# A change to a kernel

A Trainium2 kernel in Tile. Each change is traced through the code before it is run; then its result is given, and at the end why.

## The inputs

From the reference program:

~~~python
D_MODEL = 2048
BATCH = 1
SEQ = 256
DEPTH = 2
N_MIXERS = 2
N_CONV_LAYERS = (DEPTH + N_MIXERS - 1) // N_MIXERS
N_ATTN_LAYERS = DEPTH // N_MIXERS
CONV_WIDTH = 31
DIFF_HEADS = 8
DIFF_HEAD_DIM = D_MODEL // (2 * DIFF_HEADS)
DIFF_V_DIM = 2 * DIFF_HEAD_DIM
D_FF = 4 * D_MODEL
ROPE_THETA = 10000.0
Q_BLOCK = 128
DEEPNORM_ALPHA = (2.0 * DEPTH) ** 0.25
DEEPNORM_BETA = (8.0 * DEPTH) ** -0.25
LN_EPS = 1e-5
RMS_EPS = 1e-5
LAMBDA_PARAM_STD = 0.1
MAX_POS_OFFSET = 1024
kernel_name = "hybrid_conformer_conv_diff_attn_deepnorm_adaln"
~~~

The reference program's inputs, by name, type and shape:

~~~text
x: float32 [1, 256, 2048]
c: float32 [1, 2048]
positions: int32 [1, 256]
ada_w: float32 [2, 2048, 12288]
ada_b: float32 [2, 12288]
ln_mix_g: float32 [2, 2048]
ln_mix_b: float32 [2, 2048]
ln_ffn_g: float32 [2, 2048]
ln_ffn_b: float32 [2, 2048]
conv_pw1_w: float32 [1, 2048, 4096]
conv_pw1_b: float32 [1, 4096]
conv_dw_w: float32 [1, 31, 2048]
conv_dw_b: float32 [1, 2048]
conv_ln_g: float32 [1, 2048]
conv_ln_b: float32 [1, 2048]
conv_pw2_w: float32 [1, 2048, 2048]
conv_pw2_b: float32 [1, 2048]
attn_qkv_w: float32 [1, 2048, 6144]
attn_lq1: float32 [1, 128]
attn_lk1: float32 [1, 128]
attn_lq2: float32 [1, 128]
attn_lk2: float32 [1, 128]
attn_subln_g: float32 [1, 256]
attn_o_w: float32 [1, 2048, 2048]
mlp_w1: float32 [2, 2048, 8192]
mlp_b1: float32 [2, 8192]
mlp_w2: float32 [2, 8192, 2048]
mlp_b2: float32 [2, 2048]
~~~

## The kernel

This version passes the check below. Parts that the changes do not touch are left out, as marked.

~~~python
import math
from contextlib import ExitStack
import numpy as np
import concourse.bass as bass
import concourse.tile as tile
from concourse import mybir
from concourse._compat import with_exitstack
from concourse.masks import make_identity
F32 = mybir.dt.float32
F32R = mybir.dt.float32r
I32 = mybir.dt.int32
AF = mybir.ActivationFunctionType
# ... lines 13 to 15 left out
P = 128
D = 2048
S = 256
NT = S // P
KC = D // P
DFF = 4 * D
NG = 512
CW = 31
# ... lines 24 to 35 stand in the diff
AHEAD = 4
POOL_LO = (3,)
U_WAIT = 2
# ... lines 39 to 44 left out
GF_USE = (2,0,1,1)
ACT_B = (0, 2)
ACT_Q = (0,2)
# ... lines 48 to 61 stand in the diff
RMS_EPS = 1e-5
LAMBDA_INIT = 0.8 - 0.6 * math.exp(-0.3 * 1)
NEG = -1e30
SH_M, SC_M, G_M, SH_F, SC_F, G_F = range(6)
# ... lines 66 to 72 left out
def trunk(
    ctx: ExitStack,
    tc: tile.TileContext,
    x, c, positions, ada_w, ada_b, ln_mix_g, ln_mix_b, ln_ffn_g, ln_ffn_b,
    conv_pw1_w, conv_pw1_b, conv_dw_w, conv_dw_b, conv_ln_g, conv_ln_b,
    conv_pw2_w, conv_pw2_b, attn_qkv_w, attn_lq1, attn_lk1, attn_lq2, attn_lk2,
    attn_subln_g, attn_o_w, mlp_w1, mlp_b1, mlp_w2, mlp_b2, inv_freq, out,
):
    nc = tc.nc
    const = ctx.enter_context(tc.tile_pool(name="const", bufs=1))
    big = ctx.enter_context(tc.tile_pool(name="big", bufs=1))
    wraw = ctx.enter_context(tc.tile_pool(name="wraw", bufs=N_RAW))
    wsp = ctx.enter_context(tc.tile_pool(name="wsp", bufs=N_SP))
    work = ctx.enter_context(tc.tile_pool(name="work", bufs=2))
    small = ctx.enter_context(tc.tile_pool(name="small", bufs=2))
    dram = ctx.enter_context(tc.tile_pool(name="dram", bufs=2, space=bass.MemoryType.DRAM))
    early = ExitStack()
    araw = early.enter_context(tc.tile_pool(name="araw", bufs=2))
    econv = early.enter_context(tc.tile_pool(name="econv", bufs=1))
# ... lines 92 to 95 left out
    def tp_tile(name):
        return ps_tp[0].tile([P, 512], F32, tag="tp", name=name)
    def mm_bank(name):
        return ps_mm.tile([P, NG], F32, tag="mm", name=name)
    ident = const.tile([P, P], F32, name="ident")
    make_identity(nc, ident)
    ones = const.tile([P, P], F32, name="ones")
# ... lines 103 to 106 left out
        nc.gpsimd.tensor_tensor(dst, src, neg_half.broadcast_to([P, n]), op=ALU.pow)
    def load_rows(rows_list, name, queue=None):
        rt = work.tile([P, P], F32, tag="S", name=f"rows_{name}", bufs=3)
        o = 0
        for r in rows_list:
            (queue or nc.scalar).dma_start(rt[o:o + r.shape[0], :], r)
            o += r.shape[0]
        return rt[:o, :]
    def as_cols(rt, name):
        n = rt.shape[0]
        pt = tp_tile(f"pt_{name}")
# ... lines 118 to 123 left out
    c_rows = load_rows([vec_rows(c[0])], "c", nc.sync)
    adab0_rows = load_rows([vec_rows(ada_b[0])], "adab0")
    vtok = big.tile([P, NT, D], F32, tag="uTl", name="vtok")
# ... lines 127 to 139 stand in the diff
    nc.vector.tensor_tensor(cond, cond, cT, op=ALU.mult)
    condr = const.tile([P, KC, 32], F32, tag="early1", name="condr")
    nc.vector.tensor_copy(condr, cond.unsqueeze(2).broadcast_to([P, KC, 32]))
    z = big.tile([P, NT, D], F32, name="z")
    ticks, put_off, trailing = [0], [], []
    def defer(n, fn):
        put_off.append((ticks[0] + n, fn))
    def tick(n=1):
        ticks[0] += n
        due = [f for d, f in put_off if d <= ticks[0]]
        put_off[:] = [(d, f) for d, f in put_off if d > ticks[0]]
        for f in due:
            f()
        flush()
    def flush():
        while trailing:
            trailing.pop(0)()
    adab = []
# ... lines 158 to 190 stand in the diff
                nc.tensor.matmul(pt[:, f:f + 1], lhsT=st["acc"][:, f * P:(f + 1) * P], rhs=ones[:, 0:1],
                                 start=True, stop=True)
            nc.vector.tensor_tensor(m[:, f0:f0 + nf], pt[:, :nf], adab[i][:, v * KC + f0:v * KC + f0 + nf],
                                    op=ALU.add)
            if f0 + nf == KC:
                mods[(i, v)] = m
        def row(kc):
            wv = st[kc // per]
            if kc == 0 and w > NG:
                pool, tag = ((econv, "acc0") if f0 == 0 else (work, "bc_gb"))
                st["acc"] = pool.tile([P, 2 * NG], F32, tag=tag, name=f"aacc_{i}_{v}_{f0}", bufs=1)
            elif kc == 0:
                st["acc"] = work.tile([P, NG], F32, tag="C", name=f"aacc_{i}_{v}_{f0}")[:, :w]
            if kc == 0:
                nc.vector.tensor_scalar(st["acc"], wv[:, 0, :], cond[:, 0:1], None, ALU.mult)
            else:
                nc.vector.scalar_tensor_tensor(st["acc"], wv[:, kc % per, :], cond[:, kc:kc + 1],
                                               st["acc"], ALU.mult, ALU.add)
        def step(a):
            if a not in st:
                st[a] = load(a)
            for kc in range(a * per, (a + 1) * per):
                row(kc)
            if kc == KC - 1:
                defer(DVE_WAIT, finish)
        loads = [lambda a=a: st.update({a: load(a)}) for a in range(KC // per)]
        if first:
            return loads, [[lambda kc=kc: row(kc) for kc in range(a * per, (a + 1) * per)]
                           for a in range(KC // per)], finish
# ... lines 220 to 226 stand in the diff
                nc.tensor.transpose(out=pt[:, f * P:(f + 1) * P], in_=st["rows"][:, f * P:(f + 1) * P],
                                    identity=ident)
            mf = m[:, f0:f0 + nf]
            nc.vector.tensor_reduce(mf, pt[:, :w].rearrange("p (f r) -> p f r", f=nf)[:, :, 0::32], axis=AX.X,
                                    op=ALU.add)
            nc.vector.tensor_tensor(mf, mf, adab[i][:, v * KC + f0:v * KC + f0 + nf], op=ALU.add)
            if f0 + nf == KC:
                mods[(i, v)] = m
        def step(a):
            wv = st.pop(a, None)
            if wv is None:
                wv = load(a)
            if a == 0:
                st["ps"] = ps_ada.tile([P, NG], F32, tag="ada", name=f"aps_{i}_{v}_{f0}")[:, :w]
            for kc in range(a * per, (a + 1) * per):
                r = 32 * (kc % 4)
                nc.tensor.matmul(st["ps"][r:r + 32, :], lhsT=condr[:, kc, :], rhs=wv[:, kc % per, :],
                                 start=(kc < 4), stop=(kc >= KC - 4))
            if kc == KC - 1:
                st["rows"] = work.tile([P, NG], F32, tag="A", name=f"arow_{i}_{v}_{f0}")[:, :w]
                nc.scalar.copy(st["rows"], st["ps"])
                if not first:
                    defer(2, finish)
        steps = [lambda a=a: step(a) for a in range(KC // per)]
        if first:
            return [lambda a=a: st.update({a: load(a)}) for a in range(KC // per)], steps, finish
        if apart:
            return [lambda a=a: st.update({a: load(a)}) for a in range(KC // per)], steps
        return steps
    def ada_steps(i, v, q0=0, m=None):
        st = {}
        c0, nr = q0 * NG, 32 * (4 - q0)
        def step(kc):
            w = wraw.tile([P, 2048], F32, tag="raw", name=f"adaw_{i}_{v}_{kc}")[:, c0:]
# ... lines 261 to 267 left out
            if kc == KC - 1:
                st["m"] = m or mod_tile(i, v)
                def sums():
                    ps = tp_tile(f"adps_{i}_{v}")
                    for q in range(q0, 4):
                        nc.tensor.matmul(ps[32 * (q - q0):32 * (q - q0) + 32, :], lhsT=ones[:, 0:32],
                                         rhs=st["acc"][:, q * NG - c0:(q + 1) * NG - c0], start=True, stop=True)
                    rows = work.tile([P, NG], F32, tag="bc_b2", name=f"adrow_{i}_{v}", bufs=1)
                    nc.scalar.copy(rows[:nr, :], ps[:nr, :])
                    defer(COL_WAIT, lambda: columns(rows))
                def columns(rows):
                    pt = tp_tile(f"adpt_{i}_{v}")
# ... lines 280 to 283 left out
                        nc.vector.tensor_tensor(st["m"][:, 4 * q:4 * q + 4],
                                                pt.rearrange("p (j n) -> p j n", j=4)[:, :, 32 * (q - q0)],
                                                adab[i][:, v * KC + 4 * q:v * KC + 4 * q + 4], op=ALU.add)
# ... lines 287 to 307 stand in the diff
    for iv in [(1, SC_M), (1, SH_M), (1, G_M), (1, SC_F), (1, SH_F), (1, G_F)]:
        ada_q.extend(ada_steps(*iv))
    def pump_ada(n):
# ... lines 311 to 327 stand in the diff
        hi = big.tile([P, KC, S], F32R, tag=tag + "h", name=name + "_hi")
        lo = big.tile([P, KC, S], F32R, tag=tag + "l", name=name + "_lo")
        return hi, lo
    def put_split(pair, c0, n, s0, ns, src, eng=None, trail=False):
# ... lines 332 to 334 left out
        nc.scalar.copy(h, src)
        def low():
            (eng or nc.vector).tensor_tensor(l, src, h.bitcast(F32), op=ALU.subtract)
        if trail:
            trailing.append(low)
        else:
            low()
    def to_featT(src, pair, mul, add, name, c2s):
        pts = {}
        for c2 in c2s:
            pts[c2] = tp_tile(f"{name}_t{c2}")
            for j in range(2):
                cc = 2 * c2 + j
                for t in range(NT):
                    nc.tensor.transpose(out=pts[c2][:, j * S + t * P: j * S + (t + 1) * P],
                                        in_=src[:, t, cc * P:(cc + 1) * P], identity=ident)
        def rest():
            for c2, pt in pts.items():
                h32 = work.tile([P, 2, S], F32, tag="B", name=f"{name}_h{c2}")
                for j in range(2):
                    cc = 2 * c2 + j
                    if j == 0:
                        nc.vector.tensor_scalar(h32[:, j, :], pt[:, j * S:(j + 1) * S],
                                                mul[:, cc:cc + 1], add[:, cc:cc + 1], ALU.mult, ALU.add)
                    else:
                        nc.scalar.activation(h32[:, j, :], pt[:, j * S:(j + 1) * S], AF.Identity,
                                             scale=mul[:, cc:cc + 1], bias=add[:, cc:cc + 1])
                put_split(pair, 2 * c2, 2, 0, S, h32)
        return rest
# ... lines 364 to 383 left out
    def load_raw(src, name):
        raw = wraw.tile([P, 2048], F32, tag="raw", name=f"w_{name}")
# ... lines 386 to 405 left out
    def mm_parts(pss, pair, parts, kc0, first, last):
        hi, lo = pair
        for a, (wh, wl) in enumerate(parts):
            kc = kc0 + a
            for t in range(NT):
                xh = hi[:, kc, t * P:(t + 1) * P]
                xl = lo[:, kc, t * P:(t + 1) * P]
                nc.tensor.matmul(pss[t], lhsT=xh, rhs=wh, start=(kc == first), stop=False)
                nc.tensor.matmul(pss[t], lhsT=xh, rhs=wl, start=False, stop=False)
                nc.tensor.matmul(pss[t], lhsT=xl, rhs=wh, start=False, stop=(kc == last))
    jobs, halves, split = [], [], []
    def add_group(key, pair, srcs, lead=False, tail=False, pump=None, start=None, pre_t=None, on_t=None,
# ... lines 418 to 423 left out
        per = srcs[0].shape[1]
        for blk in blocks:
            if only is not None and blk[0] not in only:
                continue
            first = blk[0] == 0
# ... lines 429 to 436 left out
    def fetch(n):
        while len(split) < min(n, len(halves)):
            name, src, q, pump, eng = halves[len(split)]
            if q == 0:
                raws["raw"] = wraw.tile([P, 2048], F32, tag="raw", name=f"w_{name}")
# ... lines 442 to 447 left out
            per = src.shape[1] // 2
# ... lines 449 to 453 left out
    def run_jobs():
        banks, h = {}, 0
        for n, job in enumerate(jobs):
# ... lines 457 to 460 left out
            key, nk = job["key"], job["nk"]
            if job["kc0"] == 0:
                banks[key] = [mm_bank(f"{key}_ps{t}") for t in range(NT)]
            pss = banks[key]
            def half(j, t):
                steps = []
# ... lines 467 to 491 left out
            else:
                fetch(h + 4)
                tail = []
                for t in range(NT):
                    if job["between"]:
                        job["between"](GF_USE[2 * t])
                    for j in range(4):
# ... lines 499 to 502 left out
                        steps = half(j, [t])
                        if steps and t == 0:
                            tail = steps[0]() or []
                            nxt = jobs[n + 1] if n + 1 < len(jobs) else None
# ... lines 507 to 529 left out
    def wtiles(w2d, k0, nk, n0, width=NG):
# ... lines 531 to 547 left out
    def normalise(src, t, mv, rs, nb, js=range(4), on_act=False):
# ... lines 549 to 554 left out
    def gate_bcast(m, name):
        if late:
            gb = late["pool"].tile([P, D], F32, tag="gb", name=name)
        else:
            gb = ux[:, :D]
        pt = tp_tile(f"{name}_p")
        nc.tensor.transpose(out=pt[:KC, :P], in_=m, identity=ident)
        rows = work.tile([P, P], F32, tag="S", name=f"{name}_r", bufs=3)[:KC, :]
        nc.scalar.copy(rows, pt[:KC, :P])
        mem = dram.tile([KC, P], F32, tag="gate", name=f"{name}_d")
        nc.sync.dma_start(mem, rows)
        nc.sync.dma_start(gb, mem.rearrange("k p -> (k p)").partition_broadcast(P))
        return gb
    def bc_row(row, name, bt=None):
        if bt is None:
            bt = work.tile([P, NG], F32, tag="bc_b2", name=name, bufs=1)
# ... lines 571 to 576 left out
            gbr = work.tile([P, 2, NG], F32, tag="bc_gb", name=f"{name}_gb{q}", bufs=1)
# ... lines 578 to 587 left out
    def base_bias(gb, b2, name, step, b_row=None):
# ... lines 589 to 592 left out
                gbr = work.tile([P, 2, NG], F32, tag="bc_gb", name=f"{name}_br{q}", bufs=1)
# ... lines 594 to 601 left out
        for q in range(1, 4):
            defer(step * q, lambda q=q: quarter(q))
    def add_gated(ps, gb, t, q, name):
        sl = slice(q * NG, (q + 1) * NG)
        tmp = work.tile([P, NG], F32, tag="C", name=name)
        nc.vector.tensor_tensor(tmp, ps, gb[:, sl], op=ALU.mult)
        nc.vector.tensor_tensor(z[:, t, sl], z[:, t, sl], tmp, op=ALU.add)
    def stats_tile(name):
        return [small.tile([P, 4, 6], F32, tag=f"st{t}", name=f"{name}_st{t}") for t in range(NT)]
    def h_scalars(g, b, sc, sh, scale, name):
        mul = small.tile([P, KC], F32, tag="hmul", name=f"{name}_mul", bufs=2)
        add = small.tile([P, KC], F32, tag="hadd", name=f"{name}_add", bufs=2)
        if g is None:
            nc.vector.tensor_scalar(mul, sc, 1.0, None, ALU.add)
            return mul, sh
        s1 = small.tile([P, KC], F32, tag="hs1", name=f"{name}_s1", bufs=2)
        nc.vector.tensor_scalar(s1, sc, 1.0, None, ALU.add)
        nc.vector.scalar_tensor_tensor(mul, g, 1.0 / scale, s1, ALU.mult, ALU.mult)
        nc.vector.tensor_tensor(add, b, s1, op=ALU.mult)
        nc.vector.tensor_tensor(add, add, sh, op=ALU.add)
# ... lines 622 to 647 stand in the diff
                op=ALU.mult)
            cs[j]["dg", n].append(w)
    def conv_products(j, n):
        cs[j]["ps", n] = ps = tp_tile(f"cv_{j}_{n}")
# ... lines 652 to 658 stand in the diff
        nc.scalar.activation(cs[j]["v", n], cs[j]["ps", n][:, :S], AF.Identity,
                             bias=cv["dwb"][:, 2 * j + n:2 * j + n + 1])
    def conv_tok(j, n):
        ch = 2 * j + n
        pt = tp_tile(f"vt_{ch}")
        for t in range(NT):
            nc.tensor.transpose(out=pt[:, t * P:(t + 1) * P], in_=cs[j]["v", n][:, t * P:(t + 1) * P],
                                identity=ident)
        nc.scalar.copy(vtok[:, :, ch * P:(ch + 1) * P], pt[:, :S].rearrange("p (t n) -> p t n", t=NT))
    def conv_stats(j, n):
# ... lines 669 to 689 stand in the diff
                nc.tensor.transpose(out=pa[:, o:o + P], in_=ut[t][:, cc * P:(cc + 1) * P], identity=ident)
                nc.tensor.transpose(out=pg[:, o:o + P], in_=ut[t][:, 256 + cc * P:256 + (cc + 1) * P],
                                    identity=ident)
        nc.vector.memset(u[:, :, 0:PAD], 0.0)
        nc.vector.memset(u[:, :, UW - 1:], 0.0)
        for cc in range(2):
            ch = 2 * j + cc
            sg = work.tile([P, S], F32, tag="S", name=f"sg_{j}_{cc}", bufs=3)
            nc.scalar.activation(sg, pg[:, cc * S:(cc + 1) * S], AF.Sigmoid,
                                 bias=cv["pw1b"][:, KC + ch:KC + ch + 1], scale=1.0)
            nc.vector.scalar_tensor_tensor(u[:, cc, PAD:PAD + S], pa[:, cc * S:(cc + 1) * S],
                                           cv["pw1b"][:, ch:ch + 1], sg, ALU.add, ALU.mult)
# ... lines 702 to 709 stand in the diff
    def conv_vectors():
        convc = as_cols(small_rows["conv"], "conv")
        cv.update(pw1b=convc[:, 0:32], dwb=convc[:, 32:48], clng=convc[:, 48:64], clnb=convc[:, 64:80])
    def tap_columns():
        nc.gpsimd.memset(wct, 0.0)
        pt = tp_tile("wct_p")
# ... lines 716 to 720 left out
        for b in range(4):
            for r in range(4):
                n4 = (CW - r + 3) // 4
                dst = wcv[32 * r:32 * r + 32, :, :n4, :, b]
                src = ptv[32 * b:32 * b + 32, :, r::4, :]
                if b:
                    nc.scalar.copy(dst, src)
# ... lines 728 to 730 left out
    def other_vectors(n):
        if n == 0:
            adab.append(as_cols(small_rows["adab1"], "adab1"))
        elif n == 1:
            cv.update(lnc=as_cols(small_rows["ln"], "ln"))
        elif n == 2:
            cv.update(b1c=as_cols(small_rows["b1"], "b1"))
        else:
            cv.update(subg=as_cols(small_rows["subg"], "subg"))
            nc.vector.tensor_scalar(cv["subg"], cv["subg"], 1.0 - LAMBDA_INIT, None, ALU.mult)
# ... lines 741 to 745 left out
    ada_load, ada_step, ada_end = [], [], []
    for f0, nf in SLICES:
        sc = ada_slice_dve_steps(0, SC_M, f0, nf, m_sc)
        sh = ada_slice_steps(0, SH_M, f0, nf, m_sh, True)
        for a in range(len(sc[0])):
# ... lines 751 to 762 stand in the diff
            name, src = w_src[n_w[0]]
            w_raw.append((load_raw(src, name), name))
            n_w[0] += 1
    def split_half():
        if w_raw:
            raw, name = w_raw[0]
            q = n_w[1]
            w_parts.append(split_raw(raw[q], f"{name}_{q}"))
            n_w[1] = 1 - q
            if q:
                w_raw.pop(0)
                load_w()
    later = []
    def pending():
        fns = later[:]
        later.clear()
        for f in fns:
            f()
    def ada_pair(s):
        rows, sh_step = ada_step[s].pop(0)
        n = len(rows) // 2
        for f in rows[:n]:
            f()
        sh_step()
        def rest():
            for f in rows[n:]:
                f()
            for _ in range(2):
                if ada_load:
                    ada_load.pop(0)()
        later.append(rest)
    def alpha_x(q):
        sl = slice(q * NG, (q + 1) * NG)
# ... lines 796 to 821 stand in the diff
    while ada_step[0]:
        ada_pair(0)
        pending()
# ... lines 825 to 866 stand in the diff
        rows = work.tile([P, NG], F32, tag="bc_b2", name="pw2b", bufs=1)[0:4]
        with tc.issue_after(raws["dma"].ins):
            nc.sync.dma_start(rows, conv_pw2_b[0].rearrange("(q n) -> q n", n=NG))
        hl = work.tile([P, 2, NG], F32R, tag="X", name="pw2b_hl", bufs=3)[0:4]
        nc.scalar.copy(hl[:, 0, :], rows)
        nc.vector.tensor_tensor(hl[:, 1, :], rows, hl[:, 0, :].bitcast(F32), op=ALU.subtract)
        one = small.tile([4, 4], F32R, tag="one4", name="one4", bufs=1)
        nc.scalar.copy(one, ident[0:4, 0:4])
        bias0.update(hl=hl, one=one)
# ... lines 876 to 958 stand in the diff
    for t in range(NT):
        nc.vector.bn_aggr(mv[:, t, :], vst[t])
    nc.vector.tensor_scalar(rs, mv[:, :, 1], LN_EPS, None, ALU.add)
    inv_sqrt(rs, rs, NT)
    nc.vector.scalar_tensor_tensor(nb, mv[:, :, 0], -1.0, rs, ALU.mult, ALU.mult)
    for q in range(4):
# ... lines 965 to 970 stand in the diff
        y = work.tile([P, 2, S], F32, tag="B", name=f"swy_{c2}")
        for j in range(2):
            cc = 2 * c2 + j
            for t in range(NT):
                nc.tensor.transpose(out=pt[:, j * S + t * P: j * S + (t + 1) * P],
                                    in_=vtok[:, t, cc * P:(cc + 1) * P], identity=ident)
        for j in range(2):
            cc = 2 * c2 + j
            nc.scalar.activation(y[:, j, :], pt[:, j * S:(j + 1) * S], AF.Silu,
                                 scale=cv["clng"][:, cc:cc + 1], bias=cv["clnb"][:, cc:cc + 1])
        put_split(oT, 2 * c2, 2, 0, S, y)
    for c2 in range(3):
        swish(c2)
    fill(FILL[3])
    for c2 in range(3, 8):
        defer(max(1, c2 - 3), lambda c2=c2: swish(c2))
# ... lines 987 to 996 left out
    def out_proj(pair, w2d, gate, name, pump, at_end, start=None, hold=False, on_pool=((),) * 4, bias=None):
# ... lines 998 to 1005 left out
        def add(q, **kw):
            add_group(f"{name}_{q}", pair, wtiles(w2d, 0, KC, q * NG), tail=(q == 3), pump=pump,
                      start=start if q == 0 else None, on_t=on_t(q), on_pool=on_pool[q],
                      bias=bias and bias(q), **kw)
        for q in range(4):
            if not hold:
                add(q)
            elif q < 2:
# ... lines 1014 to 1018 left out
            add(3)
    n_t2 = [0]
# ... lines 1021 to 1030 stand in the diff
    def ada_between(n):
        for _ in range(n):
            if gf_use:
                gf_use.pop(0)()
# ... lines 1035 to 1037 left out
    out_proj(lambda: oT, conv_pw2_w[0], gate0, "pw2", pump_t2, lambda st, t: ln_t(st, t, ALPHA, "lnm0"),
# ... lines 1039 to 1041 left out
    def mlp(i, ln_g, ln_b, gcol, bcol, pump, at_end, start=None, mid=None):
        gate, sc, cur = {}, {}, {}
        st = stats_tile(f"mlp{i}")
        def begin():
            if start is not None:
                start()
            cur["hT"] = hT_pair("hT", f"hm{i}")
# ... lines 1049 to 1054 left out
        def start_gate():
            need((i, G_F))
            gate["gb"] = gate_bcast(mods[(i, G_F)], f"gbm{i}")
            base_bias(gate["gb"], mlp_b2[i], f"basem{i}", 5, ln_b)
# ... lines 1059 to 1067 left out
        for q in range(4):
            for g in range(4):
                n0 = q * D + g * NG
                def on_t1(t, ps, q=q, g=g, n0=n0):
                    us = work.tile([P, NG], F32, tag="A", name=f"us_{i}_{q}_{g}_{t}")
                    nc.scalar.copy(us, ps)
                    uT = cur["uT"]
                    def rest():
# ... lines 1076 to 1080 left out
                        f0 = i * 64 + n0 // P
                        nc.vector.tensor_tensor(r, pt.rearrange("p (a n) -> p a n", a=4),
                                                cv["b1c"][:, f0:f0 + 4].unsqueeze(2).broadcast_to([P, 4, P]), op=ALU.add)
# ... lines 1084 to 1086 left out
                first = q == 0 and g == 0
                add_group(f"w1_{i}_{q}_{g}", lambda: cur["hT"], wtiles(mlp_w1[i], 0, KC, n0), pump=pump, lead=first,
                          start=(lambda q=q: begin_q(q)) if g == 0 else None,
                          pre_t=pre_t if first else None, on_t=on_t1, prep=prep if first else None,
                          between=ada_between if first and i == 0 else None)
            for n in range(4):
                def on_t2(t, ps, q=q, n=n):
                    add_gated(ps, gate["gb"], t, n, f"w2g_{i}_{q}_{n}_{t}")
                    if q == 3:
                        nc.vector.bn_stats(st[t][:, n, :], z[:, t, n * NG:(n + 1) * NG])
                        if n == 3:
                            return at_end(st, t)
                add_group(f"w2_{i}_{q}_{n}", lambda: cur["uT"], wtiles(mlp_w2[i], q * KC, KC, n * NG), pump=pump,
# ... lines 1100 to 1107 stand in the diff
    def close_early():
        ada_between(4)
        early.close()
        ps_tp[0] = ctx.enter_context(tc.tile_pool(name="ps_tp2", bufs=4, space=PSUM))
        late["pool"] = ctx.enter_context(tc.tile_pool(name="late", bufs=1))
    n_ada0 = 7 * KC
    tiles_done = [0]
    def pump_slow():
# ... lines 1116 to 1123 left out
        while late and ada_q and n_ada0 - len(ada_q) < int(want + 1e-6):
# ... lines 1125 to 1127 left out
    at = {}
    def attn_tables():
# ... lines 1130 to 1137 left out
        at.update(cos=rope[:, 0], sinP=rope[:, 1], sinN=rope[:, 2])
# ... lines 1139 to 1141 left out
            ang = work.tile([P, 64], F32, tag="S", name=f"ang{t}{which}", bufs=3)
            nc.vector.tensor_scalar(ang, ivf, posf[:, t:t + 1], None, ALU.mult)
            kk = work.tile([P, 64], F32, tag="S", name=f"kk{t}_{which}", bufs=3)
# ... lines 1145 to 1147 left out
            rr = work.tile([P, 64], F32, tag="S", name=f"rr{t}_{which}", bufs=3)
# ... lines 1149 to 1158 left out
        lrow = work.tile([P, 4, HD], F32, tag="bc_gb", name="lrow", bufs=1)[0:1]
# ... lines 1160 to 1165 left out
        at["lam"] = const.tile([P, 1], F32, name="lam")
        def lam_sums():
            lpr = work.tile([P, 2, HD], F32, tag="S", name="lpr", bufs=3)[0:1]
# ... lines 1169 to 1178 left out
        at["mask"] = const.tile([P, 2 * P], F32, name="mask")
        nc.gpsimd.memset(at["mask"], 0.0)
        nc.gpsimd.affine_select(out=at["mask"], in_=at["mask"], pattern=[[-1, 2 * P]], compare_op=ALU.is_ge,
                                fill=NEG, base=P, channel_multiplier=1)
        steps = [positions_f]
# ... lines 1184 to 1207 left out
            p1 = work.tile([P, 4, P], F32, tag="A", name=f"rp1_{nm}{g}{t}")
# ... lines 1209 to 1222 left out
                    kv[nm] = work.tile([P, 4, S], F32, tag="X", name=f"{nm}T_{g}", bufs=3)
# ... lines 1224 to 1273 left out
            on = work.tile([P, 256], F32, tag="S", name=f"{nm}_on", bufs=3)
# ... lines 1275 to 1283 left out
            o32 = work.tile([P, 2, P], F32, tag="bc_gb", name=f"{nm}_o32", bufs=1)
# ... lines 1285 to 1288 left out
                nc.vector.tensor_scalar(o32[:, e, :], po[:, e * P:(e + 1) * P], cv["subg"][:, e:e + 1],
                                        None, ALU.mult)
            put_split(sc1["oT"], (2 * g + hh) * 2, 2, qb * P, P, o32, trail=True)
        return s1, s1b, s2, s3, s4
    plan = {False: ((4, 8, 12, 16), (5, 9, 13, 17), (7, 11, 15, 19), (10, 14, 18, 22), (13, 17, 21, 25)),
# ... lines 1294 to 1316 left out
    def last_ln(st, t):
        if t == 0:
            fin["gb"] = big.tile([P, 2, D], F32, tag="hTh", name="fin")
# ... lines 1320 to 1351 left out
def kernel(**inputs):
# ... lines 1353 to 1359 left out
    for name in _INS + ["inv_freq"]:
        a = np.ascontiguousarray(inputs[name])
        arrays[f"in_{name}_dram"] = a
        args.append(nc.dram_tensor(f"in_{name}_dram", a.shape, mybir.dt.from_np(a.dtype),
                                   kind="ExternalInput").ap())
    args.append(nc.dram_tensor("out_dram", (1, S, D), F32, kind="ExternalOutput").ap())
# ... lines 1366 to 1369 left out
~~~

## The check

Each version is built for the chip and then run in the instruction-level simulator with its race detector on. The run must end, and the outputs must be finite and agree with the reference within bounds. A version can fail by a data race, a semaphore race, a deadlock, NaN or inf, wrong values, a read of memory that it has not written, or a refusal by the build. The simulator fills memory that was never written with NaN and refuses most reads of bytes that still belong to an earlier tile. Tile gives a tile its slot at its first write; tiles of one tag take their slots in the order in which the code first writes them, while other ready work may be reordered; a deadlock over slots is found when the kernel is built. The race detector takes semaphore waits and drains, with what follows from them, as order. Queue order serves between TensorE's matmuls and transposes, except in the row-tile case below; on another engine it does not order a compute instruction's write after an earlier compute instruction's read, whatever the distance. It also counts as data races, when nothing orders them, two engines on one PSUM bank and 32-partition quadrant, reads included; two matmuls from different row tiles of one tiling mode into one bank and quadrant; and two Pool instructions in which different Q7 cores both read or both write the same 16 partitions, the cores being counted from each operand's start partition. A wait on an engine's compute instruction covers its earlier compute instructions. Most reads of SBUF or PSUM bytes last written under another tensor's name are refused, padding included.

## Change 1, to the kernel above

~~~diff
--- before.py
+++ after.py
@@ -24,12 +24,13 @@
 PAD = CW - 1
 HD = 128
 DEPTH = 2
-RES = (0, 1)
-ROT = (2, 3)
-ACC0 = 2
-SLICES = ((0, 2), (2, 4), (6, 4), (10, 4), (14, 2))
-ADA_T1 = 24
-FILL = (2, 1, 1, 2)
+NGRP = 8
+SLICES = ((0, 2), (2, 2), (4, 4), (8, 4), (12, 4))
+PAIR_AT = ((1, 3), (0, 2, 3, 5), (1, 4, 7, 10), (1, 4, 7, 10), ())
+END_AT = (5, 6, 12, 12, None)
+STAGE = ((9, 11), (13, 15), (16, 17), (18, 19), (20, 21), (22, 23), (24, 25), (26, 27))
+ADA_CONV = "DPDDPDDPDDPD"
+FILL = (1, 1, 2, 2)
 ADA_MLP = 66
 ADA_WO = 8
 ADA_T2 = 16
@@ -48,14 +49,13 @@
 END = ((2, 3), (0,), (1,), (3,), (0, 1, 2), ())
 CV_AT = 1
 OV_AT = 1
+AHEAD_ADA = 4
 SUM_WAIT = 4
 COL_WAIT = 1
 POOL_T2 = ((5,),(2,5),(2,5),())
 N_RAW = 4
 N_SP = 4
-SHIFT = ("act", "act", "act", "dve")
-END_ACT = (0, 3, 6, 9, 12, 15)
-CONV_AT = (4, 8, 12, 16, 20, 24, 28)
+ON_ACT = (0, 2, 3, 5, 6, 8, 9, 11, 13, 14)
 DVE_WAIT = 3
 ALPHA = (2.0 * DEPTH) ** 0.25
 LN_EPS = 1e-5
@@ -127,13 +127,14 @@
     taps = vtok[:4 * CW, 0, :NG]
     nc.scalar.dma_start(taps, conv_dw_w[0].rearrange("k (q c) -> (k q) c", q=4))
     small_rows = {}
+    rows_sb = work.tile([P, NG], F32, tag="bc_b2", name="small_rows", bufs=1)
     def load_small(n, name, vs):
         o = 0
         for v in vs:
             r = vec_rows(v)
-            nc.sync.dma_start(vtok[o:o + r.shape[0], 1, n * P:(n + 1) * P], r)
+            nc.sync.dma_start(rows_sb[o:o + r.shape[0], n * P:(n + 1) * P], r)
             o += r.shape[0]
-        small_rows[name] = vtok[:o, 1, n * P:(n + 1) * P]
+        small_rows[name] = rows_sb[:o, n * P:(n + 1) * P]
     cT = as_cols(c_rows, "c")
     cond = const.tile([P, KC], F32, name="cond")
     nc.scalar.activation(cond, cT, AF.Sigmoid)
@@ -158,33 +159,31 @@
     mods = {}
     def mod_tile(i, v):
         return const.tile([P, KC], F32, name=f"mod_{i}_{v}")
-    def ada_raw(name, first):
-        if pe_turn[0] > 0:
-            if pe_turn[0] % 3 == 0:
-                return ux[:, 2048:]
-        elif first:
-            n_raw[0] += 1
-            n = n_raw[0] % 6
-            if n in (2, 3):
-                return ux[:, (n - 2) * 2048:(n - 1) * 2048]
-            if n in (4, 5):
-                return wraw.tile([P, 2048], F32, tag="raw", name=name)
-        return araw.tile([P, 2048], F32, tag="araw", name=name)
-    n_raw, pe_turn = [0], [0]
+    def ada_raw(name):
+        homes = {"first": ("own", "own", ux[:, :2048], ux[:, 2048:], conv_x[:, :2048]),
+                 "conv": ("own", "weights"), "pw2": ("own", ux[:, 2048:], "own", conv_x[:, :2048])}[n_raw[1]]
+        home = homes[n_raw[0] % len(homes)]
+        n_raw[0] += 1
+        if not isinstance(home, str):
+            return home
+        pool, tag = (wraw, "raw") if home == "weights" else (araw, "araw")
+        return pool.tile([P, 2048], F32, tag=tag, name=name)
+    n_raw = [0, "first"]
     ux = big.tile([P, 4096], F32, tag="uTh", name="conv_ux")
-    def slice_tiles(i, v, f0, nf, first):
+    conv_x = econv.tile([P, 8 * (PAD + S + 1)], F32, name="conv_x")
+    def slice_tiles(i, v, f0, nf):
         n0, w = (v * KC + f0) * P, nf * P
         per = 2048 // w
         av = ada_w[i].rearrange("(kc p) n -> p kc n", p=P)
         def load(a):
-            t = ada_raw(f"aw_{i}_{v}_{f0}_{a}", first)
+            t = ada_raw(f"aw_{i}_{v}_{f0}_{a}")
             tv = t.rearrange("p (j n) -> p j n", n=w)
             nc.sync.dma_start(tv, av[:, per * a:per * (a + 1), n0:n0 + w])
             return tv
         return load, per, w
     def ada_slice_dve_steps(i, v, f0, nf, m, first=True):
         st = {}
-        load, per, w = slice_tiles(i, v, f0, nf, first)
+        load, per, w = slice_tiles(i, v, f0, nf)
         def finish():
             pt = tp_tile(f"apt_{i}_{v}_{f0}")
             for f in range(nf):
@@ -220,7 +219,7 @@
         return loads, [lambda a=a: step(a) for a in range(KC // per)]
     def ada_slice_steps(i, v, f0, nf, m, first=False, apart=False):
         st = {}
-        load, per, w = slice_tiles(i, v, f0, nf, first)
+        load, per, w = slice_tiles(i, v, f0, nf)
         def finish():
             pt = tp_tile(f"apt_{i}_{v}_{f0}")
             for f in range(nf):
@@ -287,21 +286,37 @@
                     mods[(i, v)] = st["m"]
                 defer(SUM_WAIT, sums)
         return [lambda kc=kc: step(kc) for kc in range(KC)]
-    ada_q, dve_loads, dve_q, pe_q = [], [], [], []
-    def add_dve(v, f0, m):
-        loads, steps = ada_slice_dve_steps(0, v, f0, 8, m, False)
-        dve_loads.extend(loads)
-        dve_q.extend(steps)
+    ada_q, ahead, later_ada = [], [], {"D": [], "P": []}
+    def add_later(eng, v, f0, m):
+        if eng == "D":
+            loads, steps = ada_slice_dve_steps(0, v, f0, 8, m, False)
+            later_ada["D"].extend(zip(loads, steps))
+        else:
+            for f in (f0, f0 + 4):
+                loads, steps = ada_slice_steps(0, v, f, 4, m, apart=True)
+                later_ada["P"].extend(zip(loads, steps))
     m_gm, m_scf, m_shf = mod_tile(0, G_M), mod_tile(0, SC_F), mod_tile(0, SH_F)
-    add_dve(G_M, 0, m_gm)
-    add_dve(G_M, 8, m_gm)
-    add_dve(SC_F, 0, m_scf)
-    add_dve(SC_F, 8, m_scf)
-    pe_loads = []
-    for f0 in range(0, KC, 4):
-        loads, steps = ada_slice_steps(0, SH_F, f0, 4, m_shf, apart=True)
-        pe_loads.extend(loads)
-        pe_q.extend(steps)
+    add_later("D", G_M, 0, m_gm)
+    add_later("P", G_M, 8, m_gm)
+    add_later("D", SC_F, 0, m_scf)
+    add_later("D", SC_F, 8, m_scf)
+    add_later("D", SH_F, 0, m_shf)
+    add_later("P", SH_F, 8, m_shf)
+    ada_seq = []
+    for e in ADA_CONV + "P" * sum(FILL) + "DDDDP" * 8:
+        if later_ada[e]:
+            ada_seq.append(later_ada[e].pop(0))
+    assert not any(later_ada.values()) and len(ada_seq) == 48
+    def ada_ahead():
+        if ada_seq:
+            load, step = ada_seq.pop(0)
+            load()
+            ahead.append(step)
+    def ada_next(n=1):
+        for _ in range(n):
+            if ahead:
+                ahead.pop(0)()
+                ada_ahead()
     m_gf = mod_tile(0, G_F)
     gf_load, gf_use = ada_slice_steps(0, G_F, 0, 4, m_gf, apart=True)
     ada_q.extend(ada_steps(0, G_F, 1, m_gf))
@@ -311,17 +326,6 @@
         for _ in range(n):
             if ada_q:
                 ada_q.pop(0)()
-    def pump_early(q, n=1):
-        for _ in range(n):
-            if q:
-                q.pop(0)()
-                if q is pe_q:
-                    load_pe()
-    def load_pe():
-        if pe_loads:
-            pe_turn[0] = 1 - pe_turn[0]
-            pe_loads.pop(0)()
-            pe_turn[0] = -pe_turn[0]
     def need(*ivs):
         assert all(iv in mods for iv in ivs), ivs
     def hT_pair(tag, name):
@@ -622,26 +626,25 @@
         return mul, add
     UW = PAD + S + 1
     XW = 2 * UW - 3
-    xs_buf = [ux[:, 0:4 * 2 * UW], econv.tile([P, 4 * 2 * UW], F32, name="conv_x")]
+    xs_buf = [ux[:, 0:4 * 2 * UW], conv_x]
     xs_buf = [x_.rearrange("p (b s) -> p b s", b=4) for x_ in xs_buf]
     u_buf = [ux[:, (4 + i) * 2 * UW:(5 + i) * 2 * UW].rearrange("p (n s) -> p n s", n=2) for i in range(3)]
     vst = [small.tile([P, KC, 6], F32, tag=f"vst{t}", name=f"vst{t}", bufs=1) for t in range(NT)]
     pw1v = conv_pw1_w[0].rearrange("(kc p) (h n) -> p kc h n", p=P, h=2)
     cs = [{} for _ in range(8)]
-    turn = {j: n for n, j in enumerate(ROT + RES + tuple(range(len(RES + ROT), 8)))}
     def conv_shift(j, bs=range(4)):
         u = cs[j]["u"].rearrange("p n s -> p (n s)")
         for b in bs:
             for r in range(4):
-                dst, src = xs_buf[turn[j] % 2][32 * r:32 * r + 32, b, :XW], u[32 * b:32 * b + 32, r:r + XW]
-                if (4 * b + r in END_ACT) if j == 7 else SHIFT[(r - b) % 4] == "act":
+                dst, src = xs_buf[j % 2][32 * r:32 * r + 32, b, :XW], u[32 * b:32 * b + 32, r:r + XW]
+                if 4 * b + r in ON_ACT:
                     nc.scalar.copy(dst, src)
                 else:
                     nc.vector.tensor_copy(dst, src)
     def conv_taps(j, n):
         cs[j]["dg", n] = []
         for hb in range(2):
-            w = work.tile([P, 16, 32], F32, tag="CB"[n], name=f"conv_w_{j}_{n}_{hb}")
+            w = work.tile([P, 16, 32], F32, tag="CBA"[(2 * j + n) % 3], name=f"conv_w_{j}_{n}_{hb}")
             nc.vector.tensor_tensor(
                 w, eye.unsqueeze(1).broadcast_to([P, 16, 32]),
                 wct[:, 2 * j + n, 4 * hb:4 * hb + 4].rearrange("p k b -> p (k b)").unsqueeze(2).broadcast_to([P, 16, 32]),
@@ -652,7 +655,7 @@
         for k4 in range(8):
             for b in range(4):
                 nc.tensor.matmul(ps[32 * b:32 * b + 32, :S], lhsT=cs[j]["dg", n][k4 // 4][:, (k4 % 4) * 4 + b, :],
-                                 rhs=xs_buf[turn[j] % 2][:, b, n * UW + 4 * k4:n * UW + 4 * k4 + S],
+                                 rhs=xs_buf[j % 2][:, b, n * UW + 4 * k4:n * UW + 4 * k4 + S],
                                  start=(k4 == 0), stop=(k4 == 7))
     def conv_out(j, n):
         cs[j]["v", n] = work.tile([P, S], F32, tag="S", name=f"vpe_{j}_{n}", bufs=3)
@@ -669,21 +672,12 @@
         ch = 2 * j + n
         for t in range(NT):
             nc.vector.bn_stats(vst[t][:, ch, :], vtok[:, t, ch * P:(ch + 1) * P])
-    def glu_copy(j, pss):
-        cs[j]["ut"] = []
-        for t in range(NT):
-            u_t = work.tile([P, NG], F32, tag="A", name=f"utok_{j}_{t}")
-            nc.scalar.copy(u_t, pss[t])
-            cs[j]["ut"].append(u_t)
     def glu(j):
         ut = cs[j]["ut"]
-        if turn[j] < len(u_buf):
-            u = u_buf[turn[j]]
-        else:
-            u = work.tile([P, 2, UW], F32, tag="X", name=f"u_{j}", bufs=3)
+        u = u_buf[j % 3]
         cs[j]["u"] = u
-        pa = tp_tile(f"pa_{j}")
-        pg = tp_tile(f"pg_{j}")
+        pa = mm_bank(f"pa_{j}")
+        pg = mm_bank(f"pg_{j}")
         for cc in range(2):
             for t in range(NT):
                 o = cc * S + t * P
@@ -702,8 +696,11 @@
     hT = hT_pair("hT", "h0")
     mul = small.tile([P, KC], F32, tag="hmul", name="h0_mul")
     m_sc, m_sh = mod_tile(0, SC_M), mod_tile(0, SH_M)
-    pss0 = {g: [mm_bank(f"pw1_{g}_ps{t}") for t in range(NT)] for g in RES}
-    accs = {g: [vtok[:, t, (ACC0 + r) * NG:(ACC0 + r + 1) * NG] for t in range(NT)] for r, g in enumerate(ROT)}
+    acc_sb = [work.tile([P, NT, NG], F32, tag="bc_gb", name="sums_0", bufs=1)]
+    acc_sb += [vtok[:, :, q * NG:(q + 1) * NG] for q in range(4)]
+    acc_sb += [work.tile([P, NT, NG], F32, tag="X", name=f"sums_{g}", bufs=3) for g in range(5, NGRP)]
+    for g in range(NGRP):
+        cs[g]["ut"] = [acc_sb[g][:, t, :] for t in range(NT)]
     wct = const.tile([P, KC, 8, 4], F32, name="wct")
     eye = const.tile([P, 32], F32, name="eye")
     cv = {}
@@ -751,12 +748,8 @@
             ada_load.extend([sc[0][a], sh[0][a]])
         ada_step.append([(sc[1][a], sh[1][a]) for a in range(len(sc[0]))])
         ada_end.append((sc[2], sh[2]))
-    order = [ROT + RES if nf == 2 else tuple(g for gs in zip(ROT, RES) for g in gs) for f0, nf in SLICES]
-    n_first = len(RES + ROT)
     w_src = [(f"pw1_{g}_{s}", pw1v[:, f0:f0 + nf, :, g * 256:(g + 4 // nf) * 256])
-             for s, (f0, nf) in enumerate(SLICES) for g in order[s][::4 // nf]]
-    w_src += [(f"pw1_{g}_{i}", pw1v[:, i:i + 4, :, g * 256:(g + 1) * 256])
-              for g in range(n_first, 8) for i in range(0, KC, 4)]
+             for s, (f0, nf) in enumerate(SLICES) for g in range(0, NGRP, 4 // nf)]
     w_raw, w_parts, n_w = [], [], [0, 0]
     def load_w():
         if n_w[0] < len(w_src):
@@ -796,26 +789,28 @@
         for t in range(NT):
             nc.scalar.activation(z[:, t, sl], z[:, t, sl], AF.Copy, scale=ALPHA)
     def end_ada(s):
-        f0, nf = SLICES[s]
         for f in ada_end[s]:
             f()
-        nc.vector.tensor_scalar(mul[:, f0:f0 + nf], m_sc[:, f0:f0 + nf], 1.0, None, ALU.add)
-        to_featT(z, hT, mul, m_sh, "h0", range(f0 // 2, (f0 + nf) // 2))()
-        later.extend([lambda q=q: alpha_x(q) for q in range(f0 // 4, (f0 + nf) // 4)])
+    def put_h(s, c2):
+        f0, nf = SLICES[s]
+        if 2 * c2 == f0:
+            nc.vector.tensor_scalar(mul[:, f0:f0 + nf], m_sc[:, f0:f0 + nf], 1.0, None, ALU.add)
+        to_featT(z, hT, mul, m_sh, "h0", [c2])()
+        if c2 % 2:
+            later.append(lambda: alpha_x(c2 // 2))
     def add_up(g, s, pss):
         for t in range(NT):
             if s == 0:
-                nc.scalar.copy(accs[g][t], pss[t])
+                nc.scalar.copy(cs[g]["ut"][t], pss[t])
             else:
-                nc.vector.tensor_tensor(accs[g][t], accs[g][t], pss[t], op=ALU.add)
+                nc.vector.tensor_tensor(cs[g]["ut"][t], cs[g]["ut"][t], pss[t], op=ALU.add)
     for _ in range(4):
         ada_load.pop(0)()
     for t in range(NT):
         nc.sync.dma_start(z[:, t, :], x[0, t * P:(t + 1) * P, :])
-    for _ in range(2):
+    for _ in range(4):
         load_w()
-    for _ in range(2):
-        ada_load.pop(0)()
+    ada_load.pop(0)()
     load_small(0, "conv", [conv_pw1_b[0], conv_dw_b[0], conv_ln_g[0], conv_ln_b[0]])
     adab.append(as_cols(adab0_rows, "adab0"))
     tap_columns()
@@ -825,42 +820,7 @@
     for _ in range(2):
         split_half()
     end_ada(0)
-    for s, (f0, nf) in enumerate(SLICES):
-        last = f0 + nf == KC
-        n_half = nf // 2 * n_first
-        nxt = 0 if last else len(ada_step[s + 1])
-        pair_at = {4: (0, 1, 2, 3) if n_half == 4 else (1, 3, 5, 7), 2: (2, 4), 0: ()}[nxt]
-        h = 0
-        for n, g in enumerate(order[s]):
-            pss = pss0[g] if g in RES else [tp_tile(f"pw1_{g}_{s}_ps{t}") for t in range(NT)]
-            k0, k1 = (0, KC - 1) if g in RES else (f0, f0 + nf - 1)
-            for q in range(nf // 2):
-                split_half()
-                mm_parts(pss, hT, w_parts.pop(0), f0 + 2 * q, k0, k1)
-                pending()
-                if h in pair_at:
-                    ada_pair(s + 1)
-                if nxt and h == (5 if nxt == 2 else n_half - 1):
-                    pending()
-                    end_ada(s + 1)
-                h += 1
-            if g in ROT:
-                later.append(lambda g=g, s=s, pss=pss: add_up(g, s, pss))
-                cs[g]["ut"] = accs[g]
-                if nf == 2:
-                    pending()
-            if last and n == 2:
-                glu(ROT[0])
-                glu_copy(RES[0], pss0[RES[0]])
-        if s == CV_AT:
-            conv_vectors()
-        if s == OV_AT:
-            load_small(1, "adab1", [ada_b[1]])
-            load_small(2, "b1", [mlp_b1[0], mlp_b1[1]])
-        if s == OV_AT + 1:
-            load_small(3, "ln", [ln_mix_g[0], ln_mix_b[0], ln_ffn_g[0], ln_ffn_b[0], ln_mix_g[1], ln_mix_b[1]])
-            load_small(0, "subg", [attn_subln_g[0]])
-    pending()
+    put_h(0, 0)
     gate0 = {}
     bias0 = {}
     def pw2_bias():
@@ -876,83 +836,87 @@
     plan = {}
     def at(n, fn, *args):
         plan.setdefault(n, []).append(lambda: fn(*args))
-    pairs = sorted(turn, key=turn.get)
-    for n, c in enumerate(CONV_AT):
+    for j, c in enumerate(STAGE):
         for e in range(2):
-            at(c + 2 * e + 2, conv_tok, pairs[n], e)
-            at(c + 2 * e, conv_products, pairs[n], e)
-    at(1, glu, pairs[1])
-    at(5, glu, pairs[2])
-    at(9, glu, pairs[3])
-    at(13, glu, pairs[4])
-    at(17, glu, pairs[5])
-    at(25, glu, pairs[6])
-    for n, c in enumerate(CONV_AT):
+            at(c[e] + 1, conv_out, j, e)
+    for j, c in enumerate(STAGE):
         for e in range(2):
-            at(c + 2 * e + 1, conv_out, pairs[n], e)
-            at(max(0, c + 2 * e - 3), conv_taps, pairs[n], e)
-            at(c + 2 * e + 3, conv_stats, pairs[n], e)
+            at(c[e] + 2, conv_tok, j, e)
+    for j, c in enumerate(STAGE):
+        at((4, 6)[j] if j < 2 else STAGE[j - 2][0], glu, j)
+    at(23, lambda: nc.scalar.activation(warm, ones[:, 0:1], AF.Silu))
+    for j, c in enumerate(STAGE):
+        for e in range(2):
+            at(c[e], conv_products, j, e)
+    for j, c in enumerate(STAGE):
         for b in range(4):
-            at(c - 4 + b if n < 6 else (c - 3, c - 2, c - 2, c - 1)[b], conv_shift, pairs[n], [b])
-    pw1 = {}
-    at(6, lambda: glu_copy(pairs[3], pss0[pairs[3]]))
-    at(10, lambda: glu_copy(4, pw1[4]))
-    at(16, lambda: glu_copy(5, pw1[5]))
-    at(24, lambda: glu_copy(6, pw1[6]))
+            at((5, 6, 7, 8)[b] if j == 0 else (9, 10, 11, 12)[b] if j == 1 else STAGE[j - 1][b // 2], conv_shift, j, [b])
+    for j, c in enumerate(STAGE):
+        for e in range(2):
+            at(c[e] - 2, conv_taps, j, e)
+            at(c[e] + 3, conv_stats, j, e)
     for n in range(4):
-        at((2, 3, 6, 7)[n], other_vectors, n)
-    at(29, pw2_bias)
+        at((0, 1, 2, 3)[n], other_vectors, n)
+    at(22, pw2_bias)
+    warm = small.tile([P, 1], F32, tag="warm", name="warm", bufs=1)
     def run_plan(n):
         for f in plan.pop(n, []):
             f()
-    for _ in range(2):
-        load_w()
-        dve_loads.pop(0)()
-    run_plan(0)
-    done = 0
-    for g in range(n_first, 8):
-        pw1[g] = [mm_bank(f"pw1_{g}_ps{t}") for t in range(NT)]
-        for h in range(8):
-            split_half()
-            n = 8 * (g - n_first) + h + 1
-            while done < ADA_T1 * n / 32:
-                dve_q.pop(0)()
-                done += 1
-                if done < ADA_T1 - 1:
-                    dve_loads.pop(0)()
-            mm_parts(pw1[g], hT, w_parts.pop(0), 2 * h, 0, KC - 1)
-            tick()
-            run_plan(n)
-    glu_copy(7, pw1[7])
-    for n in (33, 34):
-        run_plan(n)
-    assert not plan
-    for _ in range(3):
-        load_pe()
-    for e in range(2):
-        conv_taps(7, e)
-    glu(7)
-    conv_shift(7)
-    warm = small.tile([P, 1], F32, tag="warm", name="warm", bufs=1)
-    nc.scalar.activation(warm, ones[:, 0:1], AF.Silu)
+    for s, (f0, nf) in enumerate(SLICES):
+        last = f0 + nf == KC
+        h = 0
+        for g in range(NGRP):
+            pss = [mm_bank(f"pw1_{g}_{s}_ps{t}") for t in range(NT)]
+            for q in range(nf // 2):
+                split_half()
+                mm_parts(pss, hT, w_parts.pop(0), f0 + 2 * q, f0, f0 + nf - 1)
+                pending()
+                if h in PAIR_AT[s]:
+                    ada_pair(s + 1)
+                if not last and h >= END_AT[s]:
+                    n = h - END_AT[s] - 1
+                    if n < 0:
+                        pending()
+                        end_ada(s + 1)
+                    elif n < SLICES[s + 1][1] // 2:
+                        put_h(s + 1, SLICES[s + 1][0] // 2 + n)
+                if last:
+                    run_plan(h)
+                    if h in (2, 8, 9, 10):
+                        if h == 2:
+                            n_raw[:] = [0, "conv"]
+                        ada_ahead()
+                h += 1
+            later.append(lambda g=g, s=s, pss=pss: add_up(g, s, pss))
+        if not last:
+            pending()
+            for n in range(h - END_AT[s] - 1, SLICES[s + 1][1] // 2):
+                put_h(s + 1, SLICES[s + 1][0] // 2 + n)
+        if s == CV_AT:
+            conv_vectors()
+        if s == OV_AT:
+            load_small(1, "adab1", [ada_b[1]])
+            load_small(2, "b1", [mlp_b1[0], mlp_b1[1]])
+        if s == OV_AT + 1:
+            load_small(3, "ln", [ln_mix_g[0], ln_mix_b[0], ln_ffn_g[0], ln_ffn_b[0], ln_mix_g[1], ln_mix_b[1]])
+            load_small(0, "subg", [attn_subln_g[0]])
+    pending()
+    for n in range(len(ADA_CONV)):
+        run_plan(16 + n)
+        ada_next()
+        tick()
     first_part.__exit__(None, None, None)
+    n_raw[:] = [0, "pw2"]
     def fill(n):
         for _ in range(n):
-            pump_early(pe_q)
+            ada_next()
             tick()
+    run_plan(28)
     fill(FILL[0])
-    for e in range(2):
-        conv_products(7, e)
-    for e in range(2):
-        conv_out(7, e)
+    run_plan(29)
+    run_plan(30)
     fill(FILL[1])
-    for e in range(2):
-        conv_tok(7, e)
-        conv_stats(7, e)
-    fill(1)
-    need((0, G_M))
-    gate0["gb"] = gate_bcast(mods[(0, G_M)], "gb0")
-    tick(10)
+    assert not plan
     mv = small.tile([P, NT, 2], F32, tag="cmv", name="cln_mv", bufs=1)
     rs = small.tile([P, NT], F32, tag="crs", name="cln_rs", bufs=1)
     nb = small.tile([P, NT], F32, tag="cnb", name="cln_nb", bufs=1)
@@ -965,6 +929,9 @@
         for t in range(NT):
             normalise(vtok, t, mv[:, t, :], rs[:, t:t + 1], nb[:, t:t + 1], [q], on_act=(t == 1 and q != 3))
     fill(FILL[2])
+    tick(10)
+    need((0, G_M))
+    gate0["gb"] = gate_bcast(mods[(0, G_M)], "gb0")
     oT = hT_pair("hT", "swish")
     def swish(c2):
         pt = tp_tile(f"sw_{c2}")
@@ -1021,10 +988,9 @@
     def pump_t2():
         n_t2[0] += 1
         if n_t2[0] == 1:
-            n_t2.extend([len(dve_q), len(pe_q)])
-        for q, n in ((dve_q, n_t2[1]), (pe_q, n_t2[2])):
-            while len(q) > max(0, n * (1 - n_t2[0] / ADA_T2)):
-                pump_early(q)
+            n_t2.append(len(ahead) + len(ada_seq))
+        while len(ahead) + len(ada_seq) > max(0, n_t2[1] * (1 - n_t2[0] / ADA_T2)):
+            ada_next()
         if n_t2[0] == GF_LOAD:
             gf_load[0]()
             gf_load[1]()
@@ -1100,8 +1066,7 @@
                           start=(lambda q=q: begin_w2(q)) if n == 0 else None,
                           tail=(q == 3 and n == 3), on_t=on_t2)
     def begin_late():
-        pump_early(dve_q, 100)
-        pump_early(pe_q, 100)
+        ada_next(100)
         while not all(iv in mods for iv in [(0, SC_F), (0, SH_F)]):
             tick()
         defer(LATE_AT, close_early)
~~~

### Trace

**Step 1. Hunks in order.**
- Constants: `NGRP`, new `SLICES`, `PAIR_AT`, `END_AT`, `STAGE`, `ADA_CONV`, `FILL`, `ON_ACT`.
- `rows_sb` in work tag `bc_b2` (bufs=1) replaces `vtok[:, 1]` for small rows.
- `ada_raw`: fixed homes in `araw`, `raw`, `ux`, `conv_x`.
- `later_ada`/`ada_seq`/`ahead` replace `dve_q` and `pe_q`; 48 steps.
- `xs_buf[j % 2]`, tap tags `"CBA"`, `u_buf[j % 3]`; `pa`, `pg` move to `mm_bank`.
- Sums of all eight groups in SBUF: tag `bc_gb`, four `vtok` column blocks, three `X` slots.
- Weight order, `put_h`, plan, main loop, fills, gate moved after normalise, `pump_t2`, `begin_late`.

**Step 2. Small rows.** Can another `bc_b2` tile come between write and read? The conv rows are read by `conv_vectors` after s=1, and column block 0 is rewritten with `subg` only after s=2. `other_vectors` runs at h=0..3 of s=4; the next printed claimant, `pw2_bias`, is at 22. Row counts are 80, 96, 128, 96 and, for `subg`, 2, all at most 128. Closed by `at(22, pw2_bias)`.

**Step 3. First-phase homes.** `ux` and `conv_x` are not rotating tiles, so a load issued before the old content is read would destroy it. Five loads go out first (4, then 1): own, own, ux low, ux high, conv_x. Pair k consumes loads 2k and 2k+1; its `rest` then issues 2k+5 and 2k+6, which have the homes of exactly those two. Pair 0: 0,1 then 5,6 into own, own. Pair 1: 2,3 then 7,8 into the two ux halves. Slices hold 2, 2, 4, 4, 4 pairs, 32 loads; `PAIR_AT` gives 2, 4, 4, 4 after the two initial pairs. All pairs end in s=3, before `glu` first writes ux. Width: conv_x is 8·287 = 2296, so `[:, :2048]` fits.

**Step 4. Is every hT chunk written before its slice?** s=0 has 8 halves: end at 5, `put_h(1, 1)` at 6. s=1: end at 6, `put_h(2, 2)` at 7, and the trailing `range(1, 2)` writes chunk pair 3. s=2 and s=3 have 16 halves: end at 12, puts at 13 and 14, trailing range empty. The last pair's `rest` runs by the `pending()` before `end_ada`. `alpha_x(c2//2)` is queued only after odd c2, when both transposes of that z quarter are already issued.

**Step 5. Matmul banks and sums.** The four mm banks that the old `pss0` held at once are the supply. `add_up(g)` is queued, then run by the `pending()` after the first half of g+1, so two groups are live at most. At h=4, g=2 holds two banks, `add_up(1)` has run, and `pa`, `pg` take the other two; g=3 gets them when `glu(0)` has read them. h=9 and h=13 look alike, with g=4 and g=6. No reader there waits on a later matmul. Flags: `f0, f0 + nf - 1` opens and closes each partial group, and the first slice copies while the others add. One PSUM input per VectorE add is legal.

**Step 6. vtok as sum storage.** `taps` occupies row 0 columns 0..511, and `tap_columns()` precedes `add_up(1, 0)`. Group 1's sums lie in columns 0..511, which `conv_tok(0, 0)` overwrites from 11; `glu(1)` is at 6. Groups 2, 3, 4 are read at 9, 13, 16, while tokens for channels 4, 8, 12 come at 18, 22, 26. Each overwrite follows its read in the code, so Tile's dependency holds. The X slots: `glu(5)` at 18, and `glu(7)` at 22 is inserted in the plan before `pw2_bias`, whose `hl` takes an X slot.

**Step 7. Convolution plan.** Keys run 0..30: 0..15 in s=4, 16..27, then 28, 29, 30, so `assert not plan` holds. Shift 0 at 5..8 follows glu 0 at 4; shift j at `STAGE[j-1]` follows glu j at `STAGE[j-2][0]`. Products j-2 have read `xs_buf[j % 2]` before shift j. `glu(3)` at 13 reuses u_buf 0, last read at 8. Shifts write 571 columns; products read up to 287+28+256 = 571. Tap tags repeat every three channels with two tiles each: channel 4's taps at 14, channel 1's products at 11; channel 15's at 25, channel 12's at 24. u buffers end at 7·574 = 4018, within 4096.

**Step 8. Later ada loads.** D holds 32 and P 16. `ADA_CONV` takes 8 D and 4 P, the fills 6 P, six rounds of `DDDDP` the rest: 48. Four are ahead. Weight-pool use at h=8: all 32 weight tiles are issued by h=5, 29 popped, 3 live, one slot free; at h=10, 2 live plus one. In the pw2 phase sequence 16 goes to own after 12 is used, 17 to ux high after 13, 19 to conv_x after 15, 21 to ux high after 17. Period and depth are both four. Products 6 and 7 have left ux and conv_x by 27.

**Step 9. Accumulators and gate.** G_M 0 uses `acc0`; its last D is conv trip 11, finish due three ticks later, in `fill(FILL[1])`. SC_F 0 starts in `pump_t2`. SC_F 8 takes `bc_gb` long after `glu(0)`. G_M 12's last step falls at the end of `fill(FILL[2])`, and `tick(10)` runs its finish before `need((0, G_M))`. Gate low half `ux[:, :D]` does not meet ux high.

**Step 10. gf loads.** `gf_load[0]()` and `[1]()` now also turn the home counter. If every sequence load is consumed, 32 loads leave the counter at 0, and they take own and ux high, both free. Around pump 14, three steps would remain, one of them in ux high. The value of `GF_LOAD` is left out, so nothing is concluded from it.

**Step 11. SH_F's two finishes.** `mods[(0, SH_F)]` is set by P's f=12 finish (2 ticks), while the D half finishes in 3. Could `begin_late` go on too soon? Only if both last steps run at the very end; `pump_t2` empties the queue by its 16th call. The ticks between are in lines left out.

**Step 12. Weighing.** No printed access breaks an order. The riskiest new access is a load into `ux[:, 2048:]`, closed by `ahead.pop(0)()` preceding `ada_ahead()` with four in flight. Residual doubts are steps 10 and 11, and `bc_gb` sharing in the pw2 phase. The forecast is a pass.

Verdict before the run: it passes the check (chance of passing: 75 in 100).

### Result

The version passed the check. It also gave the right result on a Trainium2 chip.

## Why change 1 passed

A near version read memory that it had not written, or went out of bounds:

~~~text
RuntimeError: Attempt to read data for sbuf tensor vst0_122 (id: 23) accessed memory that's partially uninitialized
~~~

From that version to this one:

~~~diff
--- before.py
+++ after.py
@@ -912,12 +912,10 @@
             ada_next()
             tick()
-    conv_out(7, 1)
-    conv_tok(7, 0)
-    conv_stats(7, 0)
+    run_plan(28)
     fill(FILL[0])
-    conv_tok(7, 1)
-    conv_stats(7, 1)
+    run_plan(29)
+    run_plan(30)
     fill(FILL[1])
-    assert sorted(plan) == [28, 29, 30]
+    assert not plan
     mv = small.tile([P, NT, 2], F32, tag="cmv", name="cln_mv", bufs=1)
     rs = small.tile([P, NT], F32, tag="crs", name="cln_rs", bufs=1)
~~~

The weak place is the tail of the convolution. `bn_aggr(mv[:, t, :], vst[t])` reads all sixteen channel slots of `vst`, and each slot is written only by its own `conv_stats(j, n)`.

With `STAGE[6] = (24, 25)` and `STAGE[7] = (26, 27)`, `at(c[e] + 3, conv_stats, j, e)` puts `conv_stats(6, 1)` at 28, `conv_stats(7, 0)` at 29 and `conv_stats(7, 1)` at 30. The loop `run_plan(16 + n)` for twelve trips stops at 27. So `run_plan(28)`, `run_plan(29)` and `run_plan(30)` must come before the aggregation, and `assert not plan` proves that no entry is left behind.

The near version replaced them by hand-written calls for j = 7 only and asserted that keys 28, 29 and 30 remained. That left out the entry of pair 6: channel 13 was never put into `vst`. The message names `vst0_122` as partially uninitialized, which fits; the reader is likely `bn_aggr` for t = 0, as the message does not name the instruction.

The deciding rule is the check's: never-written memory may as a rule not be read by an instruction such as `bn_aggr`. The slot count comes from the code.

The trace in hindsight. The forecast was right. Step 7 decided it: keys 28, 29 and 30 are all run, so `assert not plan` holds. It did not follow `conv_stats(6, 1)` to key 28 or name `vst` and `bn_aggr`, the access where the near version failed. Steps 10 and 11 rested on left-out lines (`GF_LOAD`, ticks between); the pass settles in the simulator that neither doubt produced a detected fault in this version, and the chip run gave the right result too.

To carry over. When hand-placed tail calls and a keyed plan are exchanged, list every entry at the last keys, including those of the previous pair, and check that each slot the final aggregation reads has its writer run.
